# A change to a kernel

A Trainium2 kernel in Tile. Each change is traced through the code before it is run; then its result is given, and at the end why.

## The inputs

From the reference program:

~~~python
D_MODEL = 1024
BATCH = 1
SEQ = 1024
DEPTH = 1
DEC_BATCH = 8
DEC_SEQ = 1
PAST_LEN = 8192
PAGE_SIZE = 128
N_HEADS = 8
HEAD_K = D_MODEL // N_HEADS
HEAD_V = D_MODEL // N_HEADS
D_HGRN = N_HEADS * HEAD_K
D_CONV = D_MODEL
CONV_W = 3
N_META = 16
CHUNK = 32
EPS = 1e-6
SPLIT_WIDTHS = (D_HGRN, D_HGRN, N_HEADS * HEAD_V, N_HEADS * HEAD_V,
                D_CONV, D_CONV, D_CONV, D_CONV, D_MODEL, D_MODEL)
D_IN = sum(SPLIT_WIDTHS)
kernel_name = "hgrn2_shortconv_gated_hybrid_step"
_drawn_inputs = setup_inputs
def setup_inputs(seed: int = 0) -> dict:
    key = jax.random.key(seed)
    ks = jax.random.split(key, 16)
    f32 = jnp.float32
    nrm = lambda k, s, sc: jax.random.normal(k, s, f32) * sc
    return {
        "x_prompt": nrm(ks[0], (BATCH, SEQ, D_MODEL), 1.0),
        "x_sample": nrm(ks[1], (DEC_BATCH, DEC_SEQ, D_MODEL), 1.0),
        "state_hgrn": nrm(ks[2], (DEPTH, DEC_BATCH, N_HEADS, HEAD_K, HEAD_V), 0.5),
        "state_conv": nrm(ks[3], (DEPTH, DEC_BATCH, CONV_W - 1, D_CONV), 0.5),
        "meta_tokens": nrm(ks[4], (N_META, D_MODEL), 1.0),
        "w_in": nrm(ks[5], (DEPTH, D_MODEL, D_IN), D_MODEL ** -0.5),
        "norm_pre": 1.0 + nrm(ks[6], (DEPTH, D_MODEL), 0.02),
        "norm_post": 1.0 + nrm(ks[7], (DEPTH, D_MODEL), 0.02),
        "lb_logits": nrm(ks[8], (DEPTH + 1, D_HGRN), 0.5),
        "hgrn_norm": 1.0 + nrm(ks[9], (DEPTH, HEAD_V), 0.02),
        "conv_w": nrm(ks[10], (DEPTH, CONV_W, D_CONV), CONV_W ** -0.5),
        "w_a": nrm(ks[11], (DEPTH, N_HEADS * HEAD_V, D_MODEL), (N_HEADS * HEAD_V) ** -0.5),
        "w_b": nrm(ks[12], (DEPTH, D_CONV, D_MODEL), D_CONV ** -0.5),
        "w_o": nrm(ks[13], (DEPTH, D_MODEL, D_MODEL), D_MODEL ** -0.5),
    }
def setup_inputs(seed=0):
    import zlib
    import numpy as np
    out = dict(_drawn_inputs(seed))
    spreads = {}
    factors = {'norm_post': 11.742, 'hgrn_norm': 12.387}
    for name, (base, spread) in spreads.items():
        noise = np.random.default_rng([zlib.crc32(name.encode()), seed]).standard_normal(out[name].shape)
        drawn = base * np.exp(spread * noise) if base else spread * noise
        out[name] = __import__('jax').numpy.asarray(drawn.astype(out[name].dtype))
    for name, factor in factors.items():
        out[name] = (out[name] * factor).astype(out[name].dtype)
    return out
~~~

## The kernel

This version passes the check below. Parts that the changes do not touch are left out, as marked.

~~~python
from contextlib import ExitStack
import concourse.bass as bass
import concourse.tile as tile
from concourse import mybir
from concourse.masks import make_identity
from concourse._compat import with_exitstack
F32 = mybir.dt.float32
F32R = mybir.dt.float32r
I32 = mybir.dt.int32
U8 = mybir.dt.uint8
AF = mybir.ActivationFunctionType
ALU = mybir.AluOpType
EPS = 1e-6
HL = 524
# ... lines 15 to 17 left out
def cap(t, off, dims):
    a = t[:]
    return bass.AP(a.tensor, a.offset + off, ap=[list(a.ap[0])] + [list(d) for d in dims])
@with_exitstack
def hybrid_step(ctx: ExitStack, tc: tile.TileContext,
# ... lines 23 to 26 left out
    vec, act, pool, pe, sync = nc.vector, nc.scalar, nc.gpsimd, nc.tensor, nc.sync
    const = ctx.enter_context(tc.tile_pool(name="const", bufs=1))
    sb = ctx.enter_context(tc.tile_pool(name="sb", bufs=1))
# ... lines 30 to 34 left out
    def abank():
        return psg.tile([128, 512], F32, name="ga", tag="ga")
    def bbank():
        return psg.tile([128, 512], F32, name="gb", tag="gb")
    def hbank():
        return psh.tile([128, 512], F32, name="h", tag="h")
    BUFS = {"x": 2, "zs": 2, "w": 3, "wq": 5, "sm": 2, "cs": 2, "sc": 2, "st": 5}
    def slot(tag, n=NX, dt=F32):
        return sb.tile([128, n], dt, name=tag, tag=tag, bufs=BUFS.get(tag, 1))
    ident = const.tile([128, 128], F32, name="ident")
    make_identity(nc, ident)
    ones_r = const.tile([128, 128], F32R, name="ones_r")
    ones = ones_r[:, 0:128].bitcast(F32)
    one_ = slot("sm", 512)
    pool.memset(one_[:, 0:128], 1.0)
    act.copy(ones_r, one_[:, 0:128])
    half = const.tile([128, 8], F32, name="half")
    pool.memset(half, -0.5)
# ... lines 53 to 68 stand in the diff
        pool.tensor_tensor(out=out, in0=out, in1=half[0:rows, 0:n], op=ALU.pow)
    def small(n):
        return slot("st", n)
    def split(src, hi, lo, eng=None):
        act.copy(hi, src)
        (eng or vec).tensor_tensor(out=lo, in0=src, in1=hi.bitcast(F32), op=ALU.subtract)
    def load_quarter(src, kk):
        raw = slot("wq", HL)[:, 0:512]
        sync.dma_start(raw.rearrange("p (k c) -> p k c", k=4),
                       src[512 * kk:512 * kk + 512].rearrange("(k p) c -> p k c", p=128))
        return raw
    def weight(src, hi="w", lo="w", eng=None, places=None):
        raws = [load_quarter(src, kk) for kk in range(2)]
        hi, lo = places or (slot(hi, 1024, F32R), slot(lo, 1024, F32R))
        for kk in range(2):
            split(raws[kk], hi[:, 512 * kk:512 * kk + 512], lo[:, 512 * kk:512 * kk + 512], eng)
        return hi, lo
    def sec_of(sec, m):
        c0 = 1024 * sec + 128 * m
        return w_in[0][:, c0:c0 + 128]
    def mm3(pt, wh, wl, xh, xl, first, last, onto=False):
        pe.matmul(pt, wh, xh, start=first, stop=False, skip_group_check=onto)
        pe.matmul(pt, wh, xl, start=False, stop=False, skip_group_check=onto)
        pe.matmul(pt, wl, xh, start=False, stop=last, skip_group_check=onto)
    def factor(j):
        return slot(f"s{j}h", 4 * HL, F32R), slot(f"s{j}l", 4 * HL, F32R)
    def at(b, k):
        return tuple(p[:, HL * k:HL * k + HL] for p in b)
    def whole(h, l, out):
        pool.tensor_tensor(out=out, in0=h.bitcast(F32), in1=l.bitcast(F32), op=ALU.add)
    def drain(g):
        for _ in g:
            pass
    def weave(main, n_main, side, weights):
        total, due, k = float(sum(weights)), 0.0, 0
        for i in range(n_main):
            next(main, None)
            while k < len(weights) and due + 0.5 * weights[k] <= (i + 1) * total / n_main:
                due += weights[k]
                k += 1
                next(side, None)
        drain(side)
# ... lines 111 to 116 stand in the diff
    rows_of = const.tile([128, 4], I32, name="rows_of")
    pool.iota(rows_of, pattern=[[256, 4]], base=255, channel_multiplier=-1)
    wpre, scratch = slot("x", 1024), slot("zs", 1024)
    def load_chunk(c):
        xt = norm[c] = slot(NT[c], 1024)
        if c % 2:
            pool.indirect_dma_start(xt[:, 0:1024], None, xp,
# ... lines 124 to 173 stand in the diff
    def small_parts(src, to):
        here = [[HL, 4], [1, 12]]
        split(src.rearrange("p (k c) -> p k c", k=4), cap(to[0], 512, here), cap(to[1], 512, here))
    def comp(t, base, blocks, b, B):
        return cap(t, base, [[2 * B, blocks], [b, 2], [1, B]])
    tiles = [{} for _ in range(8)]
    vd = [kept.tile([8, 128], F32, name=f"vd{m}", tag=f"vd{m}") for m in range(8)]
    later = []
    def flush():
        todo, later[:] = later[:], []
        for f in todo:
            f()
    def of_head(m, t, h, c0, n):
        if t not in tiles[m]:
            tiles[m][t] = slot(t)
        return tiles[m][t][:, HL * h + c0:HL * h + c0 + n]
    def added(pt, s, out=None):
        if s is None:
            return pt
        out = s if out is None else out
        vec.tensor_tensor(out=out, in0=pt, in1=s, op=ALU.add)
        return out
    def sigmoid(y, n, out=None):
        sg = slot("cs", HL - 256)[:, 0:n] if out is None else out
        act.activation(out=sg, in_=y, func=AF.Sigmoid)
        return sg
    def i_out(m, h, c0, n, pt, s):
# ... lines 201 to 205 left out
    def f_out(m, h, c0, n, pt, s):
        out = of_head(m, "f", h, c0, n)
        sigmoid(added(pt, s, out), n, out)
        act.activation(out=out, in_=out, func=AF.Identity, scale=omlb[:, m:m + 1], bias=lb[:, m:m + 1])
    def q_out(m, h, c0, n, pt, s):
        out = of_head(m, "x", h, c0, n)
        y = added(pt, s)
        sg = sigmoid(y, n)
        later.append(lambda: (vec if s is None else pool).tensor_tensor(out=out, in0=y, in1=sg, op=ALU.mult))
    def z_out(m, h, c0, n, pt, s):
        out = of_head(m, "zs", h, c0, n)
        y = added(pt, s)
        sg = sigmoid(y, n)
        later.append(lambda: vec.scalar_tensor_tensor(out=out, in0=y, scalar=hnorm, in1=sg, op0=ALU.mult, op1=ALU.mult))
    W_HG = [0.8, 1.7, 1.7, 1.8, 1.4, 1.2, 1.9, 3.3] + [3.2] * 5 + [2.2] + [0.8, 0.8, 0.8, 1.9, 1.9, 1.2, 1.2, 1.2, 1.2]
    def hgrn(m):
        X, F, iT, ZS = (tiles[m][t] for t in ("x", "f", "it", "zs"))
        K = slot("k")
        act.activation(out=K, in_=F, func=AF.Copy, scale=-1.0, bias=1.0)
        for i, t in enumerate((F, X, ZS)):
            pool.tensor_copy(cap(smpv, 32 * m + 8 * i, [[4, 2], [1, 4]]), cap(t, 512, [[HL, 2], [1, 4]]))
        V = slot("v", 1024)
        def turned(src, to, g):
            pt = hbank()
            for j in range(4):
                c0 = HL * g + 128 * j
                pe.transpose(pt[:, 128 * j:128 * j + 128], src[:, c0:c0 + 128], ident)
            act.copy(to[:, 512 * g:512 * g + 512], pt)
        turned(iT, V, 0)
        yield
        both = [[HL, 2], [1, 512]]
        kms = slot("u", 1024)
        vec.tensor_tensor(out=cap(kms, 0, [[512, 2], [1, 512]]), in0=cap(K, 0, both), in1=cap(X, 0, both), op=ALU.mult)
        turned(iT, V, 1)
        yield
        dh, dl = slot("kt", 1024, F32R), slot("s", 1024, F32R)
        act.copy(dh[:, 0:1024], kms[:, 0:1024])
        vec.tensor_tensor(out=cap(X, 0, both), in0=cap(X, 0, both), in1=cap(F, 0, both), op=ALU.mult)
        ex = slot("ex", 24)
        pool.tensor_copy(cap(ex, 0, [[12, 2], [1, 12]]), cap(iT, 512, [[HL, 2], [1, 12]]))
        yield
        vec.tensor_tensor(out=dl[:, 0:1024], in0=kms[:, 0:1024], in1=dh[:, 0:1024].bitcast(F32), op=ALU.subtract)
        pt = hbank()
        pe.transpose(pt[0:24, 0:128], ex, ident)
        vms = slot("vms", 128)
        act.copy(vms[0:24], pt[0:24, 0:128])
        sync.dma_start(vd[m][0:4], vms[0:4])
        sync.dma_start(vd[m][4:8], vms[12:16])
        yield
        vec.tensor_tensor(out=comp(kms, 0, 256, 1, 1), in0=comp(K, 0, 256, HL + 1, 1), in1=comp(X, 1, 256, HL - 1, 1),
                          op=ALU.mult)
        parts = slot("ee", 1024, F32R)
        ph, pl = parts[:, 0:512], parts[:, 512:1024]
        act.copy(ph, kms[:, 0:512])
        yield
        vec.tensor_tensor(out=pl, in0=kms[:, 0:512], in1=ph.bitcast(F32), op=ALU.subtract)
        A = slot("a", 1024)
        pts = [hbank(), hbank()]
        for g, pt in enumerate(pts):
            pe.matmul(pt, ones_r, dh[:, 512 * g:512 * g + 512], start=True, stop=False)
            pe.matmul(pt, ones_r, dl[:, 512 * g:512 * g + 512], start=False, stop=True)
        yield
        for g, pt in enumerate(pts):
            vec.tensor_tensor(out=cap(A, 512 * g, [[128, 4], [1, 128]]), in0=cap(pt, 0, [[128, 4], [1, 128]]),
                              in1=cap(ident, 0, [[0, 4], [1, 128]]), op=ALU.mult)
        got = hbank()
        pe.matmul(got, ones_r, ph, start=True, stop=False)
        pe.matmul(got, ones_r, pl, start=False, stop=True)
        yield
# ... lines 275 to 288 left out
        ee = slot("ee", 1024)
        kmt, S0 = ee[0:24, 0:128], ee[:, 128:256]
        ke = slot("ke", 24)
        def place_scores(l, pt):
            B = 1 << l
# ... lines 294 to 300 left out
            for r in range(128 // B):
                ps, cols = slice(B * r, B * r + B), [[128, 4], [1, B]]
                off, base = B * (r - r % 2), (512 if r % 2 else B)
                part = lambda t, o: bass.AP(t.tensor, t.offset + o, ap=[list(t.ap[0])] + cols)
                act.copy(part(A[ps], base + off), part(pt[ps], B * r))
        eb, eo = F, 0
        for l in range(7):
            B = 1 << l
# ... lines 309 to 370 left out
        def read_half(g):
# ... lines 372 to 379 left out
            ms = small(4)
            for j in range(4):
                act.activation(out=onb[:, 512 * g + 128 * j:512 * g + 128 * j + 128],
                               in_=pt[:, 128 * j:128 * j + 128], func=AF.Square,
                               scale=128.0 ** -0.5, accum_out=ms[:, j:j + 1])
            rs = small(4)
# ... lines 386 to 399 left out
        yield
        chain(0, p0)
        p1 = new_states(1)
        yield
        chain(1, p1)
        r0 = read_half(0)
        yield
# ... lines 407 to 409 left out
        yield
        scaled(1, *r1)
        b0 = back(0)
        yield
        gated(0, b0)
        b1 = back(1)
        yield
        gated(1, b1)
# ... lines 418 to 539 stand in the diff
        def add(p):
            if p < len(pairs):
                a11, a21, a22 = raws[p, 0, 0], raws[p, 1, 0], raws[p, 1, 1]
                s2, s3 = sums[p] = [slot("sm", 512)[:, 0:512] for _ in range(2)]
                pool.tensor_tensor(out=s3, in0=a11, in1=a21, op=ALU.subtract)
                pool.tensor_tensor(out=a21, in0=a21, in1=a22, op=ALU.add)
                pool.tensor_tensor(out=s2, in0=a21, in1=a11, op=ALU.subtract)
        def source(i):
            p, j = divmod(i, 7)
            s2, s3 = sums.get(p, (None, None))
            if j == 6:
                return s2
            return (raws[p, 0, 0], raws[p, 0, 1], s2, raws[p, 1, 0], s3, raws[p, 1, 1])[j] if j != 2 else s2
        def high(i):
            if i < 7 * len(pairs):
                w = ops[i] = slot("w", 1024, F32R)
                act.copy(w[:, 0:512], source(i))
        def low(i):
            p, j = divmod(i, 7)
            if i < 7 * len(pairs):
                w = ops[i]
                (pool if j in pairs[p][2] else vec).tensor_tensor(
                    out=w[:, 512:1024], in0=source(i), in1=w[:, 0:512].bitcast(F32), op=ALU.subtract)
                if j == 2:
                    s2 = sums[p][0]
                    pool.tensor_tensor(out=s2, in0=raws[p, 0, 1], in1=s2, op=ALU.subtract)
        for r, kk in ((0, 0), (0, 1), (1, 0), (1, 1)):
            load(0, r, kk)
        for i in range(2):
# ... lines 569 to 574 stand in the diff
            held = {}
            for j in range(7):
                i = 7 * p + j
                if j == 0:
                    load(p + 1, 0, 0)
                    load(p + 1, 0, 1)
                if j in (1, 2):
                    load(p + 1, 1, j - 1)
                if j == 3:
                    pc = [bbank(), bbank()]
                w = ops.pop(i)
                dst = (pa, pb, pa, pc, pa, pa, pc)[j] if j > 2 else (pa, pb, pa)[j]
                onto = j in (2, 4, 5, 6)
                if j in (0, 2, 4):
                    held[j] = slot("sc", HL)
                for c, ((c0, n), pt) in enumerate(zip(chunks, dst)):
                    o = pt[:, 0:n]
                    for k in range(4):
                        xh, xl = at(factors[j], k)
                        mm3(o, w[:, 128 * k:128 * k + 128], w[:, 512 + 128 * k:640 + 128 * k],
                            xh[:, c0:c0 + n], xl[:, c0:c0 + n], k == 0 and not onto, k == 3, onto)
                    flush()
# ... lines 597 to 614 stand in the diff
        while later:
            flush()
    def head_pairs(m):
        def pair(secs, outs, n):
            return (tuple(sec_of(x, m) for x in secs), chunks_of(n), () if m else (1, 3, 5),
                    lambda r, h, c0, w, pt, s: outs[r](m, h, c0, w, pt, s), lambda: None)
        return [pair((2, 1), (i_out, f_out), HL), pair((0, 3), (q_out, z_out), HY)]
    NEW = 128
    conv = {}
    def u_pair(m):
        got = []
        def u_out(h, c0, n, a):
            C, U = got
            b = C[:, HL * h + c0:HL * h + c0 + n]
            eng = pool if h else vec
            j = c0 // 128
            cols = lambda v, o, dims: bass.AP(v.tensor, v.offset + o, ap=[list(v.ap[0])] + dims)
            eng.tensor_tensor(out=cap(U, (520 if h else 2) + 130 * j, [[130, 2], [1, 128]]),
# ... lines 633 to 635 left out
        def evac(r, h, c0, n, pt, s):
            if not got:
                got.extend((slot("it"), slot("x", 1052)))
            C = got[0]
            if r == h:
                vec.tensor_tensor(out=C[:, HL * h + c0:HL * h + c0 + n], in0=pt, in1=s, op=ALU.add)
            elif s is None:
                u_out(h, c0, n, pt)
            else:
                vec.tensor_tensor(out=s, in0=pt, in1=s, op=ALU.add)
                u_out(h, c0, n, s)
        def end():
            U = got[1]
            smp = [[6, 2], [1, 4]]
            pool.tensor_copy(U[:, 0:2], cap(U, 1045, [[-1, 2]]))
            pool.tensor_copy(cap(U, 130, [[130, 3], [1, 2]]), cap(U, 521, [[130, 3], [-1, 2]]))
            pool.tensor_copy(cap(U, 648, [[130, 4], [1, 2]]), cap(U, 129, [[130, 4], [-1, 2]]))
            pool.tensor_copy(cap(cx, NEW + 18 * m, [[1, 2]]), cap(U, 911, [[-1, 2]]))
            pool.tensor_copy(cap(cx, NEW + 18 * m + 2, [[2, 8]]), cap(cx, 16 * m + 1, [[2, 8]]))
            pool.tensor_copy(cap(cx, NEW + 18 * m + 3, [[8, 2], [2, 4]]), cap(U, 1040, smp))
            T = conv[m] = slot("zs", NY)
            def taps(h):
                d4 = [[130, 4], [1, 128]]
                o4 = cap(T, HY * h, [[128, 4], [1, 128]])
                sh = (520 + 2, 520 + 1, 520) if h else (0, 1, 2)
                act.activation(out=o4, in_=cap(U, sh[0], d4), func=AF.Copy, scale=tap(0, m))
                for j in (1, 2):
                    vec.scalar_tensor_tensor(out=o4, in0=cap(U, sh[j], d4), scalar=tap(j, m), in1=o4,
                                             op0=ALU.mult, op1=ALU.add)
            def sample_taps():
                ts = cap(T, 512, [[HY, 2], [1, 4]])
                past = lambda r: cap(cx, 16 * m + r, [[8, 2], [2, 4]])
                vec.tensor_scalar(out=ts, in0=past(0), scalar1=tap(0, m), scalar2=None, op0=ALU.mult)
                vec.scalar_tensor_tensor(out=ts, in0=past(1), scalar=tap(1, m), in1=ts, op0=ALU.mult, op1=ALU.add)
                vec.scalar_tensor_tensor(out=ts, in0=cap(U, 1040, smp), scalar=tap(2, m), in1=ts,
                                         op0=ALU.mult, op1=ALU.add)
            later.append(lambda: (taps(0), later.append(lambda: (taps(1), sample_taps()))))
        return (sec_of(5, m), sec_of(6, m)), chunks_of(518), (), evac, end
    def b_pair(m):
        def evac(r, h, c0, n, pt, s):
# ... lines 676 to 687 stand in the diff
                lambda: sync.dma_start(ob_d[m], conv[m][:, 0:NY]))))
        return (sec_of(4, m), sec_of(7, m)), chunks_of(HY), (), evac, end
    def gate_pair(sec, m, dst):
        def evac(r, h, c0, n, pt, s):
            out = slot("cs", HL - 256)[:, 0:n] if s is None else s
            sigmoid(added(pt, s), n, out)
            sync.dma_start(dst[m + r][:, HY * h + c0:HY * h + c0 + n], out)
        return (sec_of(sec, m), sec_of(sec, m + 1)), chunks_of(HY), (), evac, lambda: None
    def context_out():
        for g in range(2):
            pt = hbank()
            for j in range(4):
                c = NEW + 18 * (4 * g + j)
                pe.transpose(pt[0:18, 128 * j:128 * j + 128], cx[:, c:c + 18], ident)
            nct = slot("sm", 512)
# ... lines 703 to 750 stand in the diff
    def one(*tags, dt=F32R):
        return [place(t, 1, dt)[0] for t in tags]
    RAWS = ("it", "u", "v", "a", "ee")
    def fill(src, parts, ks, places):
        raws = {}
        for k in ks:
            raws[k] = slot(RAWS[k % 5], NY)
            sync.dma_start(raws[k], src[k])
            if src is oz_d:
                pool.tensor_copy(cap(raws[k], 512, [[HY, 2], [1, 4]]), cap(smpz, 8 * k, [[4, 2], [1, 4]]))
        his, los = places
        for k, hi, lo in zip(ks, his, los):
            split(raws[k][:, 0:NY], hi, lo)
            parts[k] = hi, lo
    def in_factor(j):
        return place(f"s{j}h", 2), place(f"s{j}l", 2)
    pa, pb = {}, {}
    tail = {j: lambda ks=ks, f=f: fill(oz_d, pa, ks, in_factor(f))
            for j, ks, f in ((0, (0, 1), 0), (1, (2, 3), 1), (2, (4, 5), 2), (3, (6, 7), 3))}
    gates = [gate_pair(8, m, ga_d) for m in (0, 2, 4, 6)] + [gate_pair(9, m, gb_d) for m in (0, 2, 4, 6)]
    stream_of = [head_pairs(0)[1]]
    for m in range(1, 8):
        vf, qz_ = head_pairs(m)
        stream_of += [vf, gates[m - 1], qz_]
# ... lines 775 to 788 stand in the diff
        banks = [b() for b in ((hbank,) * 4 if y_gemm.n % 2 else (abank, abank, bbank, bbank))]
        y_gemm.n += 1
        for k in range(8):
            ks = slice(128 * k, 128 * k + 128)
            xh, xl = parts[k]
            for (h, c0, n), pt in zip(CH_Y, banks):
                o = HY * h + c0
                mm3(pt[:, 0:n], wh[:, ks], wl[:, ks], xh[:, o:o + n], xl[:, o:o + n], k == 0, k == 7)
        for (h, c0, n), pt in zip(CH_Y, banks):
            evac(slice(HY * h + c0, HY * h + c0 + n), pt[:, 0:n])
# ... lines 799 to 803 left out
    def w_y(w, m):
        return weight(w[0][:, 128 * m:128 * m + 128], lo=("f", "s")[m % 2])
# ... lines 806 to 864 left out
    def residual(rows, y, ms, xt, dst):
        rs = small(1)
        vec.tensor_scalar(out=rs[0:rows], in0=ms[0:rows, 0:1], scalar1=ms[0:rows, 1:2], scalar2=EPS,
                          op0=ALU.add, op1=ALU.add)
# ... lines 869 to 878 left out
        vec.tensor_tensor(out=y[0:rows, hs], in0=src, in1=wpost[0:rows, hs], op=ALU.mult)
    def token_in(t):
        xt = [slot("wq", 512)[:, 0:512] for h in range(2)]
# ... lines 882 to 884 left out
    def out_step(t, h, k, pt):
        ts, hs = slice(128 * t, 128 * t + 128), slice(512 * h, 512 * h + 512)
        gh, gl = gp[k]
        wh, wl = wo[k]
        mm3(pt, gh[:, ts], gl[:, ts], wh[:, hs], wl[:, hs], k == 0, k == 7)
    banks = {(t, h): (abank, bbank, hbank, hbank)[t]() for t in range(4) for h in range(2)}
    for k in range(8):
        for (t, h), pt in banks.items():
            out_step(t, h, k, pt)
    for t in range(4):
        xt, y, ms = token_in(t), slot(("w", "x")[t % 2], 1024), small(2)
# ... lines 896 to 898 left out
    xt, y, yl, ms = slot("f", 1024), slot("w", 1024), slot("s", 1024), small(2)
    sync.dma_start(xt[0:8, 0:1024], xs)
    xt = [xt[:, 512 * h:512 * h + 512] for h in range(2)]
    for h in range(2):
        hs = slice(512 * h, 512 * h + 512)
        pt = abank()
# ... lines 905 to 910 left out
        vec.tensor_tensor(out=y[0:8, hs], in0=y[0:8, hs], in1=yl[0:8, hs], op=ALU.add)
        half_out(8, y[0:8, hs], y, ms, h)
    residual(8, y, ms, xt, y_sample.rearrange("b s d -> (b s) d"))
    for t in range(4, 8):
        xt, y, ms = token_in(t), slot(("w", "x")[t % 2], 1024), small(2)
# ... lines 916 to 925 left out
def kernel(**inputs):
# ... lines 927 to 931 left out
    for name in _INS:
        a = _np.ascontiguousarray(inputs[name])
        arrays[f"in_{name}_dram"] = a
        args.append(nc.dram_tensor(f"in_{name}_dram", a.shape, mybir.dt.from_np(a.dtype), kind="ExternalInput").ap())
    for i, (shape, dtype) in enumerate(_OUTS):
        dt = mybir.dt.from_np(_np.dtype(dtype))
        args.append(nc.dram_tensor(f"out_{i}_dram", shape, dt, kind="ExternalOutput").ap())
# ... lines 939 to 942 left out
~~~

## The check

Each version is built for the chip and then run in the instruction-level simulator with its race detector on. The run must end, and the outputs must be finite and agree with the reference within bounds. A version can fail by a data race, a semaphore race, a deadlock, NaN or inf, wrong values, a read of memory that it has not written, or a refusal by the build. The simulator fills memory that was never written with NaN and refuses most reads of bytes that still belong to an earlier tile. Tile gives a tile its slot at its first write; tiles of one tag take their slots in the order in which the code first writes them, while other ready work may be reordered; a deadlock over slots is found when the kernel is built.

## Change 1, to the kernel above

~~~diff
--- before.py
+++ after.py
@@ -53,16 +53,6 @@
     smpv = const.tile([128, 8, 4, 8], F32, name="smpv")
     smpz = const.tile([128, 64], F32, name="smpz")
     cx = const.tile([128, 272], F32, name="cx")
-    masks = const.tile([128, 5, 4, 128], U8, name="masks")
-    pi, fi = slot("sc", 128, I32), slot("sc", 128, I32)
-    pool.iota(pi[:, 0:128], pattern=[[0, 128]], base=0, channel_multiplier=1)
-    pool.iota(fi[:, 0:128], pattern=[[1, 128]], base=0, channel_multiplier=0)
-    for l in range(5):
-        if l:
-            for t in (pi, fi):
-                vec.tensor_scalar(out=t[:, 0:128], in0=t[:, 0:128], scalar1=1, scalar2=None, op0=ALU.logical_shift_right)
-        vec.tensor_tensor(out=masks[:, l], in0=cap(pi, 0, [[0, 4], [1, 128]]), in1=cap(fi, 0, [[0, 4], [1, 128]]),
-                          op=ALU.is_equal)
     def rsqrt(out, ms):
         rows, n = ms.shape[0], ms.shape[1]
         pool.tensor_scalar(out=out, in0=ms, scalar1=EPS, scalar2=None, op0=ALU.add)
@@ -111,6 +101,8 @@
     def chunks_of(n):
         return (0, 256), (256, n - 256)
     CH_Y = tuple((h, c0, n) for h in range(2) for c0, n in chunks_of(HY))
+    ordered = ExitStack()
+    ordered.enter_context(tc.manual_schedule())
     b11, b21, t2, b12, t3, t4, b22 = (factor(j) for j in range(7))
     NT = ("u", "a", "s", "ee", "kt", "v", "x", "zs")
     norm = {}
@@ -124,50 +116,62 @@
                                     bass.IndirectOffsetOnAxis(ap=rows_of[:, c // 2:c // 2 + 1], axis=0))
         else:
             sync.dma_start(xt[:, 0:1024], xp[128 * c:128 * c + 128, :])
-    def normalise(rows, xt):
-        ms = small(1)
-        act.activation(out=scratch[0:rows], in_=xt[0:rows, 0:1024], func=AF.Square, scale=1.0 / 32.0,
+    scale = {}
+    def square(c, rows=128):
+        ms, rs = small(1), small(1)
+        act.activation(out=scratch[0:rows], in_=norm[c][0:rows, 0:1024], func=AF.Square, scale=1.0 / 32.0,
                        accum_out=ms[0:rows])
-        rs = small(1)
         rsqrt(rs[0:rows], ms[0:rows])
-        vec.scalar_tensor_tensor(out=xt[0:rows, 0:1024], in0=xt[0:rows, 0:1024], scalar=rs[0:rows, 0:1],
-                                 in1=wpre[0:rows], op0=ALU.mult, op1=ALU.mult)
-    def turn(xt, kk, to, c0):
-        pt = hbank()
+        scale[c] = rs
+    def normalise(c, rows=128):
+        xt = norm[c][0:rows, 0:1024]
+        vec.scalar_tensor_tensor(out=xt, in0=xt, scalar=scale[c][0:rows, 0:1], in1=wpre[0:rows],
+                                 op0=ALU.mult, op1=ALU.mult)
+    turned_ = {}
+    def turn(c, kk):
+        pt = turned_[c, kk] = hbank()
         for k in range(4):
-            pe.transpose(pt[:, 128 * k:128 * k + 128], xt[:, 512 * kk + 128 * k:512 * kk + 128 * k + 128], ident)
+            pe.transpose(pt[:, 128 * k:128 * k + 128], norm[c][:, 512 * kk + 128 * k:512 * kk + 128 * k + 128], ident)
+    def turn_high(c, kk, to):
         here = [[HL, 4], [1, 128]]
-        split(cap(pt, 0, [[128, 4], [1, 128]]), cap(to[0], c0, here), cap(to[1], c0, here))
-    def prep_chunk(c):
-        xt = norm[c]
-        normalise(128, xt)
+        act.copy(cap(to[0], 128 * (c // 2), here), cap(turned_[c, kk], 0, [[128, 4], [1, 128]]))
+    def turn_low(c, kk, to):
+        here = [[HL, 4], [1, 128]]
+        vec.tensor_tensor(out=cap(to[1], 128 * (c // 2), here), in0=cap(turned_.pop((c, kk)), 0, [[128, 4], [1, 128]]),
+                          in1=cap(to[0], 128 * (c // 2), here).bitcast(F32), op=ALU.subtract)
+    def turns(c):
         for kk in range(2):
-            turn(xt, kk, ((b11, b12), (b21, b22))[kk][c % 2], 128 * (c // 2))
+            turn(c, kk)
+    def highs(c):
+        for kk in range(2):
+            turn_high(c, kk, ((b11, b12), (b21, b22))[kk][c % 2])
+    def lows(c):
+        for kk in range(2):
+            turn_low(c, kk, ((b11, b12), (b21, b22))[kk][c % 2])
     def block(c, kk):
         return norm[c][:, 512 * kk:512 * kk + 512]
     def less(out, a, b, eng):
         eng.tensor_tensor(out=out, in0=a, in1=b, op=ALU.subtract)
-    def sums12(i, e1=None, e2=None):
+    def sums12(i):
         c = 2 * i
-        less(block(c + 1, 0), block(c + 1, 0), block(c, 0), e1 or pool)
-        less(block(c + 1, 1), block(c + 1, 1), block(c + 1, 0), e2 or vec)
-    def sums34(i, e1=None, e2=None):
+        less(block(c + 1, 0), block(c + 1, 0), block(c, 0), vec)
+        less(block(c + 1, 1), block(c + 1, 1), block(c + 1, 0), vec)
+    def sums34(i):
         c = 2 * i
-        less(block(c, 0), block(c + 1, 1), block(c, 0), e1 or pool)
-        less(block(c, 1), block(c, 1), block(c + 1, 1), e2 or pool)
+        less(block(c, 0), block(c + 1, 1), block(c, 0), pool)
+        less(block(c, 1), block(c, 1), block(c + 1, 1), pool)
     def load_small():
-        xt = slot("k", 1024)
+        xt = norm["s"] = slot("k", 1024)
         sync.dma_start(xt[0:16, 0:1024], meta_tokens)
         sync.dma_start(xt[16:24, 0:1024], xs)
-        return xt
-    def prep_small(xt):
-        normalise(24, xt)
-        B = slot("sm", 192)
+    def turn_small():
+        pts = [hbank(), hbank()]
         for kk in range(2):
-            pt = hbank()
             for k in range(4):
                 c0 = 512 * kk + 128 * k
-                pe.transpose(pt[:, 24 * k:24 * k + 24], xt[0:24, c0:c0 + 128], ident[0:24, 0:24])
+                pe.transpose(pts[kk][:, 24 * k:24 * k + 24], norm["s"][0:24, c0:c0 + 128], ident[0:24, 0:24])
+        B = slot("sm", 192)
+        for kk, pt in enumerate(pts):
             act.copy(cap(B, 96 * kk, [[12, 4], [48, 2], [1, 4]]), cap(pt, 16, [[24, 4], [4, 2], [1, 4]]))
             act.copy(cap(B, 96 * kk + 4, [[12, 4], [48, 2], [1, 8]]), cap(pt, 15, [[24, 4], [-8, 2], [-1, 8]]))
         return [B[:, 48 * i:48 * i + 48] for i in range(4)]
@@ -418,122 +422,25 @@
         for h in range(2):
             sync.dma_start(oz_d[m][:, HY * h:HY * h + HY], ZS[:, HL * h:HL * h + HY])
         yield
-    load_chunk(0)
-    sync.dma_start(wpre, norm_pre.broadcast_to([128, 1024]))
-    load_chunk(2)
-    pv = slot("sm", 512)
-    sync.dma_start(pv[0:16, 0:128], lb_logits.rearrange("j (m c) -> (j m) c", c=128))
-    sync.dma_start(pv[16:40, 0:128], conv_w[0].rearrange("j (m c) -> (j m) c", c=128))
-    sync.dma_start(pv[40:41, 0:128], hgrn_norm)
-    pvp = hbank()
-    pe.transpose(pvp[:, 0:41], pv[0:41, 0:128], ident[0:41, 0:41])
-    vecs = const.tile([128, 41], F32, name="vecs")
-    act.copy(vecs, pvp[:, 0:41])
-    hnorm = vecs[:, 40:41]
-    def tap(j, m):
-        return vecs[:, 16 + 8 * j + m:17 + 8 * j + m]
-    lbt = const.tile([128, 4, 8], F32, name="lbt")
-    lb, omlb, mx, e1 = lbt[:, 0], lbt[:, 1], lbt[:, 2], lbt[:, 3]
-    vec.tensor_tensor(out=mx, in0=vecs[:, 0:8], in1=vecs[:, 8:16], op=ALU.max)
-    vec.tensor_tensor(out=lb, in0=vecs[:, 0:8], in1=mx, op=ALU.subtract)
-    vec.tensor_tensor(out=e1, in0=vecs[:, 8:16], in1=mx, op=ALU.subtract)
-    act.activation(out=lb, in_=lb, func=AF.Exp)
-    act.activation(out=e1, in_=e1, func=AF.Exp)
-    vec.tensor_tensor(out=e1, in0=e1, in1=lb, op=ALU.add)
-    vec.reciprocal(out=e1, in_=e1)
-    vec.tensor_tensor(out=lb, in0=lb, in1=e1, op=ALU.mult)
-    vec.tensor_scalar(out=omlb, in0=lb, scalar1=-1.0, scalar2=1.0, op0=ALU.mult, op1=ALU.add)
-    wp = (t4[0][:, 0:1024], t4[1][:, 0:1024])
-    def plain(h, c0, n):
-        banks = abank()[:, 0:n], bbank()[:, 0:n]
-        for (wh, wl), pt in zip((wi, wf), banks):
-            for k in range(8):
-                xh, xl = at(((b11, b12), (b21, b22))[k // 4][h], k % 4)
-                ks = slice(128 * k, 128 * k + 128)
-                mm3(pt, wh[:, ks], wl[:, ks], xh[:, c0:c0 + n], xl[:, c0:c0 + n], k == 0, k == 7)
-        def rest():
-            for out, pt in zip((i_out, f_out), banks):
-                out(0, h, c0, n, pt, None)
-        return rest
-    def part(to, which, i):
-        turn(norm[2 * i + (which in (1, 2))], which in (2, 4), to, 128 * i)
-    C0, C1 = chunks_of(HL)
-    wi = weight(sec_of(2, 0), eng=pool)
-    prep_chunk(0)
-    load_chunk(1)
-    prep_chunk(2)
-    wf = weight(sec_of(1, 0), eng=pool, places=wp)
-    load_chunk(3)
-    for c in (4, 6):
-        load_chunk(c)
-    xsmall = load_small()
-    for c in (5, 7):
-        load_chunk(c)
-    done = plain(0, *C0)
-    prep_chunk(1)
-    prep_chunk(3)
-    done()
-    done = plain(1, *C0)
-    prep_chunk(4)
-    prep_chunk(6)
-    blocks = prep_small(xsmall)
-    for b, to in zip(blocks, (b11, b12, b21, b22)):
-        small_parts(b, to)
-    done()
-    sums12(0)
-    sums12(1)
-    part(t2, 2, 0)
-    done = plain(0, *C1)
-    prep_chunk(5)
-    prep_chunk(7)
-    s11, s12, s21, s22 = blocks
-    for out, a, b, to in ((s12, s12, s11, None), (s22, s22, s12, t2), (s11, s22, s11, t3), (s21, s21, s22, None)):
-        less(out, a, b, vec)
-        if to:
-            small_parts(out, to)
-    done()
-    part(t2, 2, 1)
-    sums12(2)
-    sums12(3)
-    done = plain(1, *C1)
-    part(t2, 2, 2)
-    part(t2, 2, 3)
-    for i in range(4):
-        sums34(i)
-    done()
-    factors = [b11, b21, t2, b12, t3, t4, b22]
-    def later_sets():
-        part(b12, 1, 0)
-        part(b12, 1, 1)
-        small_parts(s12, b12)
-        yield
-        part(b12, 1, 2)
-        part(b12, 1, 3)
-        yield
-        for i in range(4):
-            part(t3, 3, i)
-            if i % 2:
-                yield
-        small_parts(s21, t4)
-        for i in range(4):
-            part(t4, 4, i)
-            if i % 2:
-                yield
-        cp = hbank()
-        for h in range(2):
-            cst = slot("sc", 512)
-            sync.dma_start(cst[0:16, 0:512],
-                           state_conv[0].rearrange("b j d -> (b j) d")[:, 512 * h:512 * h + 512])
-            for m in range(4):
-                pe.transpose(cp[:, 64 * h + 16 * m:64 * h + 16 * m + 16], cst[0:16, 128 * m:128 * m + 128],
-                             ident[0:16, 0:16])
-        vec.tensor_copy(cx[:, 0:128], cp[:, 0:128])
-        yield
     def spilled(name):
         return [kept.tile([128, NY], F32, name=f"{name}{m}", tag=f"{name}{m}") for m in range(8)]
     oz_d, ob_d, ga_d, gb_d = (spilled(n) for n in ("oz", "ob", "ga", "gb"))
     def strassen(pairs, tail):
         raws, sums, ops = {}, {}, {}
+        def after(j, c, c0, n, o, of_c, held, evac, end):
+            cols = slice(c0, c0 + n)
+            if j in (0, 2, 4):
+                act.copy(held[j][:, cols], o)
+            if j == 1:
+                evac(0, 0, c0, n, o, held[0][:, cols])
+            if j == 4:
+                evac(1, 1, c0, n, of_c[:, 0:n], held[4][:, cols])
+            if j == 5:
+                evac(1, 0, c0, n, o, None)
+            if j == 6:
+                evac(0, 1, c0, n, o, held[2][:, cols])
+                if c:
+                    end()
         def load(p, r, kk):
             if p < len(pairs):
                 raws[p, r, kk] = load_quarter(pairs[p][0][r], kk)
@@ -569,6 +476,7 @@
             high(i)
             low(i)
         add(0)
+        yield
         for p, (_, chunks, _, evac, end) in enumerate(pairs):
             spare = p % 2 and p >= FREE_H
             pa, pb = [hbank() if spare else abank() for _ in range(2)], [bbank(), bbank()]
@@ -597,18 +505,7 @@
                     (low if c else high)(i + 2)
                     if j == 4 and c:
                         add(p + 1)
-                    if j in (0, 2, 4):
-                        act.copy(held[j][:, c0:c0 + n], o)
-                    if j == 1:
-                        evac(0, 0, c0, n, o, held[0][:, c0:c0 + n])
-                    if j == 4:
-                        evac(1, 1, c0, n, pc[c][:, 0:n], held[4][:, c0:c0 + n])
-                    if j == 5:
-                        evac(1, 0, c0, n, o, None)
-                    if j == 6:
-                        evac(0, 1, c0, n, o, held[2][:, c0:c0 + n])
-                        if c:
-                            end()
+                    later.append(lambda a=(j, c, c0, n, o, pc[c] if j > 2 else None, held, evac, end): after(*a))
                     if c and p == len(pairs) - 1 and j in tail:
                         tail[j]()
                     yield
@@ -676,12 +573,12 @@
             t = conv[m][:, HY * h + c0:HY * h + c0 + n]
             y = added(pt, s)
             if r == 0:
-                (vec if h else pool).tensor_tensor(out=t, in0=t, in1=y, op=ALU.mult)
+                vec.tensor_tensor(out=t, in0=t, in1=y, op=ALU.mult)
             else:
                 sg = sigmoid(y, n)
                 def rest():
-                    (pool if h else vec).tensor_tensor(out=sg, in0=y, in1=sg, op=ALU.mult)
-                    later.append(lambda: vec.tensor_tensor(out=t, in0=t, in1=sg, op=ALU.mult))
+                    vec.tensor_tensor(out=sg, in0=y, in1=sg, op=ALU.mult)
+                    vec.tensor_tensor(out=t, in0=t, in1=sg, op=ALU.mult)
                 later.append(rest)
         def end():
             later.append(lambda: later.append(lambda: later.append(
@@ -703,48 +600,56 @@
             act.copy(nct[0:18], pt[0:18])
             sync.dma_start(conv_p_out[0, 0][:, 512 * g:512 * g + 512], nct[0:2])
             sync.dma_start(conv_s_out[0].rearrange("b j d -> (b j) d")[:, 512 * g:512 * g + 512], nct[2:18])
-    def sample_step(m):
-        f, q, z, kk = (cap(smpv, 32 * m + 8 * i, [[1, 8]]) for i in range(4))
-        sin, vb = slot("a", 1024), slot("ee", 1024)
+    def sample_state(m):
+        sin, vb = slot(("a", "u")[m % 2], 1024), slot(("ee", "v")[m % 2], 1024)
         sync.dma_start(sin.rearrange("p (b v) -> p b v", b=8), state_hgrn[0, :, m].rearrange("b k v -> k b v"))
         vda = vd[m][:]
         sync.dma_start(vb.rearrange("p (b v) -> p b v", b=8),
                        bass.AP(vda.tensor, vda.offset, ap=[[0, 128], [128, 8], [1, 128]]))
-        pool.tensor_scalar(out=kk, in0=f, scalar1=-1.0, scalar2=1.0, op0=ALU.mult, op1=ALU.add)
-        s3 = [[128, 8], [1, 128]]
-        over = lambda i: cap(smpv, 32 * m + 8 * i, [[1, 8], [0, 128]])
-        yield
-        vec.tensor_tensor(out=cap(sin, 0, s3), in0=cap(sin, 0, s3), in1=over(0), op=ALU.mult)
-        yield
-        pool.tensor_tensor(out=cap(vb, 0, s3), in0=cap(vb, 0, s3), in1=over(3), op=ALU.mult)
-        yield
-        vec.tensor_tensor(out=sin, in0=sin, in1=vb, op=ALU.add)
-        sync.dma_start(hgrn_s_out[0, :, m].rearrange("b k v -> k b v"), sin.rearrange("p (b v) -> p b v", b=8))
-        yield
-        vec.tensor_copy(cap(qz, 0, [[33, 8]]), q)
-        pt = hbank()
-        for b in (0, 2, 4, 6, 1, 3, 5, 7):
-            q0 = 32 * (b // 2)
-            pe.matmul(pt[q0:q0 + 32, 0:128], qz[:, 32 * b:32 * b + 32], sin[:, 128 * b:128 * b + 128],
-                      start=(b % 2 == 0), stop=(b % 2 == 1))
-        act.copy(vb[:, 0:128], pt[:, 0:128])
-        yield
-        pt = hbank()
-        pe.transpose(pt[:, 0:128], vb[:, 0:128], ident)
-        ov, o3 = cap(pt, 0, [[34, 4], [1, 2]]), [[2, 4], [1, 2]]
-        so = slot("so", 24)
-        act.activation(out=cap(so, 0, o3), in_=ov, func=AF.Square)
-        vec.tensor_tensor(out=cap(so, 8, o3), in0=ov, in1=cap(smpv, 32 * m + 16, o3), op=ALU.mult)
-        yield
-        pt = hbank()
-        pe.matmul(pt[:, 0:8], ones, so[:, 0:8], start=True, stop=True)
-        vec.tensor_scalar(out=so[:, 16:24], in0=pt[:, 0:8], scalar1=1.0 / 128.0, scalar2=None, op0=ALU.mult)
-        rsqrt(so[:, 16:24], so[:, 16:24])
-        vec.tensor_tensor(out=smpz[:, 8 * m:8 * m + 8], in0=so[:, 8:16], in1=so[:, 16:24], op=ALU.mult)
-        yield
+        return sin, vb
+    N_SAMPLE = 10
     def sample_steps():
+        loaded = sample_state(0)
         for m in range(8):
-            yield from sample_step(m)
+            f, q, z, kk = (cap(smpv, 32 * m + 8 * i, [[1, 8]]) for i in range(4))
+            sin, vb = loaded
+            pool.tensor_scalar(out=kk, in0=f, scalar1=-1.0, scalar2=1.0, op0=ALU.mult, op1=ALU.add)
+            if m < 7:
+                loaded = sample_state(m + 1)
+            yield
+            s3 = [[128, 8], [1, 128]]
+            over = lambda i: cap(smpv, 32 * m + 8 * i, [[1, 8], [0, 128]])
+            vec.tensor_tensor(out=cap(sin, 0, s3), in0=cap(sin, 0, s3), in1=over(0), op=ALU.mult)
+            pool.tensor_copy(cap(qz, 0, [[33, 8]]), q)
+            yield
+            vec.tensor_tensor(out=cap(vb, 0, s3), in0=cap(vb, 0, s3), in1=over(3), op=ALU.mult)
+            yield
+            vec.tensor_tensor(out=sin, in0=sin, in1=vb, op=ALU.add)
+            sync.dma_start(hgrn_s_out[0, :, m].rearrange("b k v -> k b v"), sin.rearrange("p (b v) -> p b v", b=8))
+            yield
+            pt = hbank()
+            for b in (0, 2, 4, 6, 1, 3, 5, 7):
+                q0 = 32 * (b // 2)
+                pe.matmul(pt[q0:q0 + 32, 0:128], qz[:, 32 * b:32 * b + 32], sin[:, 128 * b:128 * b + 128],
+                          start=(b % 2 == 0), stop=(b % 2 == 1))
+            yield
+            act.copy(vb[:, 0:128], pt[:, 0:128])
+            yield
+            pt = hbank()
+            pe.transpose(pt[:, 0:128], vb[:, 0:128], ident)
+            yield
+            ov, o3 = cap(pt, 0, [[34, 4], [1, 2]]), [[2, 4], [1, 2]]
+            so = slot("so", 24)
+            act.activation(out=cap(so, 0, o3), in_=ov, func=AF.Square)
+            vec.tensor_tensor(out=cap(so, 8, o3), in0=ov, in1=cap(smpv, 32 * m + 16, o3), op=ALU.mult)
+            yield
+            pt = hbank()
+            pe.matmul(pt[:, 0:8], ones, so[:, 0:8], start=True, stop=True)
+            yield
+            act.activation(out=so[:, 16:24], in_=pt[:, 0:8], func=AF.Copy, scale=1.0 / 128.0)
+            rsqrt(so[:, 16:24], so[:, 16:24])
+            pool.tensor_tensor(out=smpz[:, 8 * m:8 * m + 8], in0=so[:, 8:16], in1=so[:, 16:24], op=ALU.mult)
+            yield
     def place(tag, n, dt=F32R):
         t = slot(tag, n * NX, dt)
         return [t[:, NX * i:NX * i + NY] for i in range(n)]
@@ -775,14 +680,186 @@
     stream_of += [gates[7]] + [f(m) for m in range(8) for f in (u_pair, b_pair)]
     FREE_H = 25
     stream = strassen(stream_of, tail)
-    weave(stream, 14, later_sets(), [2, 2, 1.7, 1.7, 1.7, 1.7, 2.5])
+    C0, C1 = chunks_of(HL)
+    factors = [b11, b21, t2, b12, t3, t4, b22]
+    load_chunk(0)
+    load_chunk(1)
+    load_chunk(3)
+    sync.dma_start(wpre, norm_pre.broadcast_to([128, 1024]))
+    load_chunk(2)
+    ri = [load_quarter(sec_of(2, 0), kk) for kk in range(2)]
+    pv = slot("sm", 512)
+    sync.dma_start(pv[0:16, 0:128], lb_logits.rearrange("j (m c) -> (j m) c", c=128))
+    sync.dma_start(pv[16:40, 0:128], conv_w[0].rearrange("j (m c) -> (j m) c", c=128))
+    sync.dma_start(pv[40:41, 0:128], hgrn_norm)
+    rf = [load_quarter(sec_of(1, 0), kk) for kk in range(2)]
+    load_chunk(4)
+    load_chunk(6)
+    load_small()
+    wi, wf = (tuple(p[:, 0:1024] for p in t) for t in (t3, t4))
+    def w_high(r, w, kk):
+        act.copy(w[0][:, 512 * kk:512 * kk + 512], r[kk])
+    def w_low(r, w, kk):
+        ks = slice(512 * kk, 512 * kk + 512)
+        pool.tensor_tensor(out=w[1][:, ks], in0=r[kk], in1=w[0][:, ks].bitcast(F32), op=ALU.subtract)
+    def plain(w, h, c0, n):
+        pt = (abank if w is wi else bbank)()[:, 0:n]
+        for k in range(8):
+            xh, xl = at(((b11, b12), (b21, b22))[k // 4][h], k % 4)
+            ks = slice(128 * k, 128 * k + 128)
+            mm3(pt, w[0][:, ks], w[1][:, ks], xh[:, c0:c0 + n], xl[:, c0:c0 + n], k == 0, k == 7)
+        return lambda: (i_out if w is wi else f_out)(0, h, c0, n, pt, None)
+    square(0)
+    load_chunk(5)
+    square(2)
+    load_chunk(7)
+    normalise(0)
+    turns(0)
+    square(1)
+    normalise(2)
+    highs(0)
+    turns(2)
+    lows(0)
+    for kk in range(2):
+        w_high(ri, wi, kk)
+        w_low(ri, wi, kk)
+    highs(2)
+    lows(2)
+    pvp = hbank()
+    pe.transpose(pvp[:, 0:41], pv[0:41, 0:128], ident[0:41, 0:41])
+    vecs = const.tile([128, 41], F32, name="vecs")
+    act.copy(vecs, pvp[:, 0:41])
+    hnorm = vecs[:, 40:41]
+    def tap(j, m):
+        return vecs[:, 16 + 8 * j + m:17 + 8 * j + m]
+    lbt = const.tile([128, 4, 8], F32, name="lbt")
+    lb, omlb, mx, e1 = lbt[:, 0], lbt[:, 1], lbt[:, 2], lbt[:, 3]
+    vec.tensor_tensor(out=mx, in0=vecs[:, 0:8], in1=vecs[:, 8:16], op=ALU.max)
+    vec.tensor_tensor(out=lb, in0=vecs[:, 0:8], in1=mx, op=ALU.subtract)
+    vec.tensor_tensor(out=e1, in0=vecs[:, 8:16], in1=mx, op=ALU.subtract)
+    act.activation(out=lb, in_=lb, func=AF.Exp)
+    act.activation(out=e1, in_=e1, func=AF.Exp)
+    vec.tensor_tensor(out=e1, in0=e1, in1=lb, op=ALU.add)
+    vec.reciprocal(out=e1, in_=e1)
+    vec.tensor_tensor(out=lb, in0=lb, in1=e1, op=ALU.mult)
+    vec.tensor_scalar(out=omlb, in0=lb, scalar1=-1.0, scalar2=1.0, op0=ALU.mult, op1=ALU.add)
+    for kk in range(2):
+        w_high(rf, wf, kk)
+        w_low(rf, wf, kk)
+    square(3)
+    normalise(1)
+    e1 = plain(wi, 0, *C0)
+    turns(1)
+    normalise(3)
+    highs(1)
+    turns(3)
+    lows(1)
+    e2 = plain(wf, 0, *C0)
+    square(4)
+    normalise(4)
+    highs(3)
+    lows(3)
+    e1()
+    turns(4)
+    square(6)
+    normalise(6)
+    highs(4)
+    lows(4)
+    e2()
+    e1 = plain(wi, 1, *C0)
+    turns(6)
+    square("s", 24)
+    normalise("s", 24)
+    highs(6)
+    lows(6)
+    e2 = plain(wf, 1, *C0)
+    square(5)
+    normalise(5)
+    s11, s12, s21, s22 = turn_small()
+    for b, to in ((s11, b11), (s12, b12), (s21, b21), (s22, b22)):
+        small_parts(b, to)
+    e1()
+    turns(5)
+    square(7)
+    normalise(7)
+    highs(5)
+    lows(5)
+    e2()
+    e1 = plain(wi, 0, *C1)
+    turns(7)
+    for out, a, b in ((s12, s12, s11), (s22, s22, s12), (s11, s22, s11), (s21, s21, s22)):
+        less(out, a, b, vec)
+    small_parts(s22, t2)
+    highs(7)
+    lows(7)
+    e2 = plain(wf, 0, *C1)
+    for i in range(4):
+        sums12(i)
+    next(stream)
+    for i in range(4):
+        sums34(i)
+    e1()
+    turn(1, 1)
+    turn(3, 1)
+    e2()
+    e1 = plain(wi, 1, *C1)
+    for c in (1, 3):
+        turn_high(c, 1, t2)
+        turn_low(c, 1, t2)
+    turn(5, 1)
+    turn(7, 1)
+    e2 = plain(wf, 1, *C1)
+    for c in (5, 7):
+        turn_high(c, 1, t2)
+        turn_low(c, 1, t2)
+    e1()
+    later.append(e2)
+    masks = const.tile([128, 5, 4, 128], U8, name="masks")
+    def later_sets():
+        todo = [(c + 1, 0, b12) for c in (0, 2, 4, 6)] + [(c, 0, t3) for c in (0, 2, 4, 6)]
+        todo += [(c, 1, t4) for c in (0, 2, 4, 6)]
+        for n in range(0, 14, 2):
+            for c, kk, to in todo[n:n + 2]:
+                turn(c, kk)
+            if n == 2:
+                small_parts(s12, b12)
+            if n == 4:
+                small_parts(s11, t3)
+                small_parts(s21, t4)
+            for c, kk, to in todo[n - 2:n] if n else ():
+                turn_high(c, kk, to)
+                turn_low(c, kk, to)
+            yield
+        cst = [slot("sc", 512) for _ in range(2)]
+        for h in range(2):
+            sync.dma_start(cst[h][0:16, 0:512],
+                           state_conv[0].rearrange("b j d -> (b j) d")[:, 512 * h:512 * h + 512])
+        pi, fi = slot("cs", 128, I32), slot("cs", 128, I32)
+        pool.iota(pi[:, 0:128], pattern=[[0, 128]], base=0, channel_multiplier=1)
+        pool.iota(fi[:, 0:128], pattern=[[1, 128]], base=0, channel_multiplier=0)
+        for l in range(5):
+            if l:
+                for t in (pi, fi):
+                    vec.tensor_scalar(out=t[:, 0:128], in0=t[:, 0:128], scalar1=1, scalar2=None,
+                                      op0=ALU.logical_shift_right)
+            vec.tensor_tensor(out=masks[:, l], in0=cap(pi, 0, [[0, 4], [1, 128]]), in1=cap(fi, 0, [[0, 4], [1, 128]]),
+                              op=ALU.is_equal)
+        yield
+        cp = hbank()
+        for m in range(8):
+            pe.transpose(cp[:, 16 * m:16 * m + 16], cst[m // 4][0:16, 128 * (m % 4):128 * (m % 4) + 128],
+                         ident[0:16, 0:16])
+        act.copy(cx[:, 0:128], cp[:, 0:128])
+        yield
+    weave(stream, 14, later_sets(), [1] * 9)
     for m in range(8):
         weave(stream, 42, hgrn(m), W_HG)
     qz = slot("kt", 256)
     pool.memset(qz, 0.0)
-    weave(stream, 14 * 14, sample_steps(), [1] * 64)
+    weave(stream, 14 * 14, sample_steps(), [1] * (8 * N_SAMPLE))
     drain(stream)
     context_out()
+    ordered.close()
     merged = place("s4h", 2, F32) + place("s4l", 2, F32) + place("s5h", 2, F32) + place("s5l", 2, F32)
     def y_gemm(w, parts, evac):
         wh, wl = w
~~~

### Trace

1. Hunks, in order.
- H1: the `masks` setup leaves the top (tag "sc" before, "cs" after).
- H2: `tc.manual_schedule()` is entered; `ordered.close()` follows `context_out()`.
- H3: `normalise` is split into `square`/`normalise`, and `turn` into `turn`/`turn_high`/`turn_low` (tags "st", "h"). `turn_small` takes two "h" banks.
- H4: the prologue is removed; `after(...)` collects the evacuations.
- H5: a `yield` after `add(0)`.
- H6: the evacuations are deferred through `later`; held tiles are in "sc" (2 slots), banks "ga", "gb", "h".
- H7: engines change in the `b_pair` evac.
- H8: `sample_state` prefetches into a/u and ee/v; `N_SAMPLE = 10`.
- H9: new prologue, `wi`, `wf` placed in t3, t4; new `later_sets`; new weave weights.

2. `manual_schedule`. The trace covers both readings: code order kept per engine, or order left to the scheduler.

3. Data in the deferred `after`. It runs at the `flush()` behind the next step's matmuls. Does a matmul touch a bank before its deferred reader? The order is mm(j,0), mm(j,1), mm(j+1,0).
- after(0,0) copies pa[0] after mm(0,1); the next write of pa[0] is mm(2,0).
- after(4,0) runs after mm(4,1), and mm(5,0) on pa[0] comes later. after(4,1) runs after mm(5,0), ahead of mm(5,1) on pa[1].
- after(4,1) reads pc[1] ahead of mm(6,1).
- `pc[c] if j > 2` is bound as a default argument, and `held` is a new dict per pair.

Every reader precedes the overwriting matmul.

4. Bank slots under deferral. The `psg`/`psh` pool lines are left out. The passing code holds `banks` with two "ga", two "gb" and four "h" at once, and 2+2+4 = 8 banks, so those are the counts.
- pc[0] at (3,0) needs pb[0], read by after(1,0) at (1,1).
- The next pa[0] needs after(5,0), run at (5,1). The next pa[1] needs after(5,1), run at (6,0).
- The next pb[1] needs after(6,1), run at the next (0,0).
- `e2` (wf, 1, C1) sits in "gb" and is flushed at (0,0) of pair 0. pb[0] at (1,0) takes the other slot, and pb[1] at (1,1) follows the flush.

No bank waits on later code.

5. Tag "sc", 2 slots. held[0] is first written by after(0,0), held[2] by after(2,0), held[4] by after(4,0).
- held[4] needs held[0] released. It is read in after(1,1) at (2,0). `q_out` defers a `tensor_tensor` on `y`, which is `s` in place, to (2,1), still ahead of (4,1).
- The next held[0] is written at (0,1) of pair p+1, while held[2] of pair p may still be live. It needs held[4] released: after(4,1) at (5,0), `z_out`'s deferred read at (5,1). Free.
- The next held[2] at (2,1) needs the old held[2]: after(6,1) at the next (0,0), deferred read at (0,1). Free.

6. `cst` in `later_sets`, also "sc". With weights `[1] * 9` and 14 steps, side k runs when k + 0.5 ≤ (i+1)·9/14.
- k=0..6 run at i = 0, 2, 3, 5, 6, 8, 10; k=7 at i=11 (7.71 ≥ 7.5); k=8 at i=13 (9 ≥ 8.5).
- `next(stream)` consumed the new yield, so i maps to (j,c) = divmod(i,2), and i=11 is (5,1).
- At that point held[2] is live. It is read by after(6,0) at the flush in i=13 and by after(6,1) at the next pair's (0,0).
- held[4] was last read at (5,1), so one slot is free and cst[0] takes it.
- cst[1] is written by DMA in the same step and needs a slot: either cst[0]'s or held[2]'s.
- cst[0] is released after the transposes m=0..3 at k=8. Those need only cst[0] and a bank, so cst[1]'s DMA can follow them, and m=4..7 then wait on that DMA.

On TensorE the order is m=0..3, then m=4..7, with no cycle. The cst[1] DMA blocks the sync queue from i=11 to i=13 if code order is kept. The sync work needed before that point is the load of pair 1's weights, issued at j=0..2, earlier. Pair 0 is `q_out`/`z_out` and issues no sync DMA in evacuation. The result is a stall and no deadlock.

7. `pi`, `fi` in "cs" (2 slots) at i=11.
- The sigmoid tile of after(4,1) was read at (5,1).
- after(5,0) ran at the flush in (5,1). It is `z_out` with `sigmoid` into a new "cs" tile, whose vector reader is deferred to the flush at (6,0), i=12.
- So at i=11 one "cs" slot is held and `pi` takes the other. `fi`'s iota needs a slot. `pi` is released only after the `is_equal` ops, which read `fi`, so `fi` needs the sigmoid tile's slot.
- That slot is freed by `vec.scalar_tensor_tensor(out=out, in0=y, scalar=hnorm, in1=sg, ...)`, written at i=12.
- The mask ops on VectorE, written at i=11, stand ahead of it in code and wait on `fi`.

If VectorE keeps code order, the cycle is: `is_equal` waits on `fi`, `fi` waits on the slot, the slot waits on a VectorE instruction behind `is_equal`. The Trainium skill's page "PSUM — Partial Sum Buffer" states that the ScalarE, VectorE and GpSimdE queues are strict FIFO. If the scheduler may reorder ready work, the deferred multiply goes first: it needs pa[0] and `sg`, both ready, and the cycle opens. The next "cs" tile (after(5,1), i=12) comes after `fi` in write order, and the multiply does not depend on it.

8. The flush order in step 7, checked again. `flush` takes `todo = later[:]` and clears the list. At (5,1), `todo` holds the deferred read from after(4,1), appended during the flush at (5,0), and then after(5,0), appended after it. after(5,0) calls `evac(1, 0, ..., o, None)`, so `outs[1]` = `z_out`, which allocates `sg` and appends its reader to the new `later`. The tile is live across the yield at i=11, as step 7 has it.

9. Step 6 under kept order has a related case. after(6,0) reads held[2] in place and takes no "sc" slot. The next held[0] comes after k=8. No second cycle arises there.

10. Factor timing in `later_sets`.
- b12 is written high/low at n=2 (i=2) and n=4 (i=3), before j=3 at i=6. Plain C1 read the old b12 earlier.
- t3 is written at n=6 (i=5) and n=8 (i=6), before j=4 at i=8.
- t4 is written at n=10 (i=8) and n=12 (i=10). j=5, c=0 runs at i=10 before side k=6 and reads columns 0:256, from chunks 0 and 2, written at i=8. Columns 256:512 arrive at i=10, ahead of c=1 at i=11.
- `small_parts` into t3 and t4 at i=3 comes after the last `plain`.
- "h" holds at most 4 banks: two new turns plus two pending.

The sums give the same values as before, since `s11` and `s21` are not overwritten again.

11. "wq", 5 slots. `ri` (2) and `rf` (2) are freed in the prologue before the stream's loads. "sm": `B` stays live to i=3, and `add(0)` takes two tiles at `next(stream)`. With `B` that makes 3 live tiles on 2 slots. s3's pool write comes first and takes the free slot; s2 needs `B` released at i=3, and `high(2)` on ScalarE at i=0 reads s2, ahead of the `small_parts` copies. The passing code also kept `B` into `later_sets`, until `small_parts(s21, t4)` near i=8. It ran only by reordering, because t4 and b12 were writable after the plains. With code order kept, `act.copy(w, s2)` at i=0 precedes `small_parts(s12, b12)` at i=2 on ScalarE, and this is a cycle met earlier than the one in step 7.

12. Sample steps. There are ten yields per head, and the tags alternate, so each prefetch takes the slots of head m−1, whose readers are all written earlier. GpSimd touches only SBUF operands, and the `b_pair` ops that may read PSUM moved to VectorE.

13. Weighing. Values, shapes and engines check out. Two slot cycles appear if `manual_schedule` keeps code order per engine, which the hand-interleaved prologue points to. The first is "sm": `B` is live while s2 needs its slot, and ScalarE reads s2 before it frees `B`. The second is "cs": `fi` waits on a slot freed by a later VectorE instruction. Both vanish only if ready work is still reordered. The forecast is a deadlock over slots, found when the kernel is built.

Verdict before the run: it deadlocks (chance of passing: 14 in 100).

### Result

The version deadlocked.

~~~text
DeadlockException: Deadlock detected!
Tile wq_682 (needed by I-683, InstDMACopy from kernel.py::67) is waiting for a slot of tag 'wq' (without tag= or offset=, a tile's tag is its name) of pool 'sb' (bufs=5); all of that tag's slots are held by wq_566, wq_568, wq_570, wq_572, wq_680.
Tile sm_580 (needed by I-584, InstTensorTensor from kernel.py::453) is waiting for a slot of tag 'sm' (without tag= or offset=, a tile's tag is its name) of pool 'sb' (bufs=2); all of that tag's slots are held by sm_452, sm_581.
If the tiles on a line above must be live at the same time, raise bufs= for their tag or give some of them another tag.
  line 1016, in kernel: with tile.TileContext(nc) as tc:
~~~

## Trying a fix

Step 11's `B` cycle: sm_452 is `B`, sm_581 is `s3`, sm_580 at I-584 is `s2`; wq_682, pair 1's second load, waits behind them. `B` needs storage outside "sm"; tag "k" is free after `turn_small`. Step 7's `fi` cycle is mended too.

~~~diff
--- before.py
+++ after.py
@@ -171,5 +171,5 @@
                 c0 = 512 * kk + 128 * k
                 pe.transpose(pts[kk][:, 24 * k:24 * k + 24], norm["s"][0:24, c0:c0 + 128], ident[0:24, 0:24])
-        B = slot("sm", 192)
+        B = slot("k", 192)
         for kk, pt in enumerate(pts):
             act.copy(cap(B, 96 * kk, [[12, 4], [48, 2], [1, 4]]), cap(pt, 16, [[24, 4], [4, 2], [1, 4]]))
@@ -227,6 +227,4 @@
         K = slot("k")
         act.activation(out=K, in_=F, func=AF.Copy, scale=-1.0, bias=1.0)
-        for i, t in enumerate((F, X, ZS)):
-            pool.tensor_copy(cap(smpv, 32 * m + 8 * i, [[4, 2], [1, 4]]), cap(t, 512, [[HL, 2], [1, 4]]))
         V = slot("v", 1024)
         def turned(src, to, g):
@@ -242,4 +240,6 @@
         vec.tensor_tensor(out=cap(kms, 0, [[512, 2], [1, 512]]), in0=cap(K, 0, both), in1=cap(X, 0, both), op=ALU.mult)
         turned(iT, V, 1)
+        for i, t in enumerate((F, X, ZS)):
+            pool.tensor_copy(cap(smpv, 32 * m + 8 * i, [[4, 2], [1, 4]]), cap(t, 512, [[HL, 2], [1, 4]]))
         yield
         dh, dl = slot("kt", 1024, F32R), slot("s", 1024, F32R)
@@ -835,5 +835,5 @@
             sync.dma_start(cst[h][0:16, 0:512],
                            state_conv[0].rearrange("b j d -> (b j) d")[:, 512 * h:512 * h + 512])
-        pi, fi = slot("cs", 128, I32), slot("cs", 128, I32)
+        pi, fi = slot("k", 128, I32), slot("cs", 128, I32)
         pool.iota(pi[:, 0:128], pattern=[[0, 128]], base=0, channel_multiplier=1)
         pool.iota(fi[:, 0:128], pattern=[[1, 128]], base=0, channel_multiplier=0)
@@ -857,5 +857,5 @@
     qz = slot("kt", 256)
     pool.memset(qz, 0.0)
-    weave(stream, 14 * 14, sample_steps(), [1] * (8 * N_SAMPLE))
+    weave(stream, 14 * 14, sample_steps(), [1] * (9 * N_SAMPLE))
     drain(stream)
     context_out()
~~~

`B`, `pi` and `K` now share "k" in order, and `fi` takes the free "cs" slot. Two hidden early reads are mended: `hgrn` copied `X` before its deferred write, and `tail[3]` at step 189 read `smpz` before head 7's write at 194, now 173. The main risk is "f", with one slot: `f_out` for head m+1 writes at step 9 while `eb` still names the old `F`, in lines likely on VectorE. Chance of passing: 42 in 100.

The patched version deadlocked.

~~~text
DeadlockException: Deadlock detected!
Tile sm_1258 (needed by I-1262, InstTensorTensor from kernel.py::453) is waiting for a slot of tag 'sm' (without tag= or offset=, a tile's tag is its name) of pool 'sb' (bufs=2); all of that tag's slots are held by sm_1259, sm_935.
Tile wq_1353 (needed by I-1354, InstDMACopy from kernel.py::67) is waiting for a slot of tag 'wq' (without tag= or offset=, a tile's tag is its name) of pool 'sb' (bufs=5); all of that tag's slots are held by wq_1048, wq_1050, wq_1107, wq_1145, wq_1351.
Tile f_1253 (needed by I-1254, InstTensorTensor from kernel.py::198) is waiting for a slot of tag 'f' (without tag= or offset=, a tile's tag is its name) of pool 'sb' (bufs=1); all of that tag's slots are held by f_363.
If the tiles on a line above must be live at the same time, raise bufs= for their tag or give some of them another tag.
[cut]
~~~

### A second try, on top of the first

The first try's cause was right: the `B` cycle is gone, and a fault that it hid shows. f_1253 at I-1254, line 198, is head 1's `F`, first written by `added` in `f_out`; f_363 is head 0's, and "f" has one slot. The `vf` pair opens each weave, so `after(4,0)` makes that VectorE write at step 9, while `hgrn(0)` still has `eb = F` from step 11 on, likely read by VectorE in left-out lines. Under `manual_schedule` the write bars those reads. At that flush `low(6)` is also barred, which fits sm_1258 (`add`'s `s2`, with sm_1259 and sm_935 holding) and wq_1353 as followers. The message is cut. A repair must write the next `F` after the old one's last use; a second slot costs about 4 KiB of a nearly full SBUF, so the `vf` pair moves last.

~~~diff
--- before.py
+++ after.py
@@ -677,5 +677,5 @@
     for m in range(1, 8):
         vf, qz_ = head_pairs(m)
-        stream_of += [vf, gates[m - 1], qz_]
+        stream_of += [gates[m - 1], qz_, vf]
     stream_of += [gates[7]] + [f(m) for m in range(8) for f in (u_pair, b_pair)]
     FREE_H = 25
~~~

`F` of the next head is now first written at step 37 of 42, behind the level loop. `i_out` ends in the next weave's step 0, ahead of `turned(iT, V, 1)`. The next `X` moves up to step 19 and `ZS` to step 24; each tag has two slots, but left-out lines of `hgrn` may take one, or keep `F` to the end. Other order cycles may also lie behind the cut message, so failure stays likelier. Chance of passing: 36 in 100.

The patched version passed the check.

The run confirms that the order cycles over "sm" and "f" are gone from the build, and the outputs agree; the patched version was not run on a chip. No run tested the `pi`, `smpv` or `N_SAMPLE` hunk alone. The last use of `F`, its engine, the SBUF room and the step in which `i_out` ends were guessed from left-out lines. "The next `X` moves up to step 19": the write is at step 18. Given up: the `vf` pair's early place. The second `cst` load still stalls.

## Why change 1 failed

The message's `sm` line is the cause of the first deadlock. A further tile of a full tag waits for a holder's last reader, and under kept code order that reader must not stand behind an instruction that needs the waiting tile. The rule comes from the code and the two messages, and it rests on `tc.manual_schedule()` keeping code order per engine, which they fit. The earlier kernel also asked for three "sm" tiles, likely protected by the scheduler moving `small_parts` ahead.

The second fault has the same rule across heads. Tag "f" has one slot, so the next head's `F` may be first written only behind the old one's last use. Before the change, reordering likely let `hgrn` finish with the old `F` first. Which left-out line holds that last use is not shown; moving the `vf` pair to the end of each weave put the write behind it.

On a chip. The build stops while the instructions are being ordered, so no program exists and nothing reaches a chip.

On a chip. The build stops while the instructions are being ordered, so no program exists and nothing reaches a chip.

The trace in hindsight. Step 11 decided the first failure.

Step 4 stops one flush short: "The next pa[0] needs after(5,0), run at (5,1)". With `s` None, `z_out` defers its read of pa[0] to (6,0) and of pa[1] to (6,1), still before the next pair.

The trace did not count tag "f", which the first patched version deadlocked on. Step 13's "Two slot cycles appear" was therefore short by one. Step 12 did not compare the last `smpz` write with `tail[3]`, and no step saw that the deferred `X` write fell behind the copy into `smpv`; both follow from the code, and no run shows them alone. Step 13's "Values, shapes and engines check out" is therefore false as to the values.

Step 12's "the `b_pair` ops that may read PSUM moved to VectorE" is false too. The ops that left GpSimd had `s` given, so their `y` was a held tile in SBUF; the case with `s` None was on VectorE before the change.

Steps 7, 11 and 13 rested on a guess about `manual_schedule`, which both deadlocks fit. Step 11 did not follow the stall to "wq". Step 7's cycle was not run alone.

To carry over. When a change puts Tile code under a fixed instruction order, count the live tiles of each tag against its `bufs`, across loop rounds too. For a tile that must wait, check that the holder's last reader does not come behind the first write or a reader of the waiting tile, either on the same engine or through a chain of waits that crosses engines.
